# A change to a kernel

A Trainium2 kernel in Tile for eight cores. Each change is traced through the code before it is run; then its result is given, and at the end why.

## The inputs

From the reference program:

~~~python
D_MODEL = 1024
BATCH = 1
SEQ = 256
DEPTH = 1
N_MEM = 256
MEM_HEADS = 4
MEM_HEAD_DIM = 128
MEM_WIDTH = MEM_HEADS * MEM_HEAD_DIM
GDN_HEADS = 4
GDN_HEAD_DIM = 128
GDN_WIDTH = GDN_HEADS * GDN_HEAD_DIM
GDN_CONV = 4
GDN_CHUNK = 64
CONV_WIDTH = 512
SHORT_CONV = 3
N_BRANCH = 3
N_EXPERTS = 32
TOP_K = 4
D_FF_EXPERT = 1024
SWIGLU_LIMIT = 7.0
SWIGLU_ALPHA = 1.702
MOE_BLOCK = 256
LN_EPS = 1e-5
RMS_EPS = 1e-6
DEEPNORM_ALPHA = (2 * DEPTH) ** 0.25
DEEPNORM_BETA = (8 * DEPTH) ** -0.25
IN_SPLIT_SIZES = (3 * GDN_WIDTH, GDN_HEADS, GDN_HEADS, GDN_WIDTH,
                  CONV_WIDTH, CONV_WIDTH, CONV_WIDTH, MEM_WIDTH, N_BRANCH * D_MODEL)
D_IN_PROJ = 3 * GDN_WIDTH + 2 * GDN_HEADS + GDN_WIDTH + 3 * CONV_WIDTH + MEM_WIDTH + N_BRANCH * D_MODEL
kernel_name = 'hybrid_gdn_shortconv_memxattn_moe_deepnorm'
_drawn_inputs = setup_float32
def setup_float32(seed: int = 0) -> dict:
    key = jax.random.key(0)
    ks = jax.random.split(key, 24)
    f32 = jnp.float32
    L = DEPTH
    def nrm(k, shape, scale):
        return jax.random.normal(k, shape, f32) * scale
    dt = jnp.exp(jax.random.uniform(ks[7], (L, GDN_HEADS), f32, float(np.log(1e-3)), float(np.log(1e-1))))
    return {
        'x': nrm(ks[0], (BATCH, SEQ, D_MODEL), 1.0),
        'mem': nrm(ks[1], (BATCH, N_MEM, D_MODEL), 1.0),
        'ln0_g': 1.0 + nrm(ks[2], (D_MODEL,), 0.02),
        'ln0_b': nrm(ks[3], (D_MODEL,), 0.02),
        'w_in': nrm(ks[4], (L, D_MODEL, D_IN_PROJ), D_MODEL ** -0.5),
        'conv_qkv': nrm(ks[5], (L, GDN_CONV, 3 * GDN_WIDTH), GDN_CONV ** -0.5),
        'conv_mix': nrm(ks[6], (L, SHORT_CONV, CONV_WIDTH), SHORT_CONV ** -0.5),
        'a_log': jnp.log(jax.random.uniform(ks[8], (L, GDN_HEADS), f32, 1.0, 16.0)),
        'dt_bias': dt + jnp.log(-jnp.expm1(-dt)),
        'gdn_norm': 1.0 + nrm(ks[9], (L, GDN_HEAD_DIM), 0.02),
        'w_mem_kv': nrm(ks[10], (L, D_MODEL, 2 * MEM_WIDTH), D_MODEL ** -0.5),
        'w_br': nrm(ks[11], (L, N_BRANCH, GDN_WIDTH, D_MODEL), GDN_WIDTH ** -0.5),
        'w_o': nrm(ks[12], (L, D_MODEL, D_MODEL), DEEPNORM_BETA * D_MODEL ** -0.5),
        'ln1_g': 1.0 + nrm(ks[13], (L, D_MODEL), 0.02),
        'ln1_b': nrm(ks[14], (L, D_MODEL), 0.02),
        'w_router': nrm(ks[15], (L, D_MODEL, N_EXPERTS), D_MODEL ** -0.5),
        'b_router': nrm(ks[16], (L, N_EXPERTS), 0.01),
        'w_gate_up': nrm(ks[17], (L, N_EXPERTS, D_MODEL, 2 * D_FF_EXPERT), D_MODEL ** -0.5),
        'b_gate_up': nrm(ks[18], (L, N_EXPERTS, 2 * D_FF_EXPERT), 0.01),
        'w_down': nrm(ks[19], (L, N_EXPERTS, D_FF_EXPERT, D_MODEL), DEEPNORM_BETA * D_FF_EXPERT ** -0.5),
        'b_down': nrm(ks[20], (L, N_EXPERTS, D_MODEL), 0.01),
        'ln2_g': 1.0 + nrm(ks[21], (L, D_MODEL), 0.02),
        'ln2_b': nrm(ks[22], (L, D_MODEL), 0.02),
    }
def setup_float32(seed=0):
    import zlib
    import numpy as np
    out = dict(_drawn_inputs(seed))
    spreads = {}
    factors = {'gdn_norm': 4.293,
     'b_router': 2.933,
     'b_gate_up': 8.0,
     'b_down': 8.0,
     'ln2_g': 2.751,
     'ln2_b': 2.828}
    for name, (base, spread) in spreads.items():
        noise = np.random.default_rng([zlib.crc32(name.encode()), seed]).standard_normal(out[name].shape)
        drawn = base * np.exp(spread * noise) if base else spread * noise
        out[name] = __import__('jax').numpy.asarray(drawn.astype(out[name].dtype))
    for name, factor in factors.items():
        out[name] = (out[name] * factor).astype(out[name].dtype)
    return out
def setup_inputs():
    return {k: jnp.asarray(v).astype(jnp.bfloat16) for k, v in setup_float32(0).items()}
~~~

## The kernel

This version passes the check below. Parts that the changes do not touch are left out, as marked.

~~~python
from contextlib import ExitStack
import ml_dtypes
import numpy as np
import concourse.bass as bass
from concourse import mybir
ACT = mybir.ActivationFunctionType
ALU = mybir.AluOpType
AX = mybir.AxisListType
BF = mybir.dt.bfloat16
F32 = mybir.dt.float32
ALPHA = 2.0 ** 0.25
G8 = [list(range(8))]
SLOTS = 64
NW = 15
EXP_SET, LN_SET = 0, 6
def input_shard_spec():
    c = ("core_a", "core_b", "hbm")
    return {
        "w_br": (None, None, None, c),
        "w_o": (None, None, c),
        "w_gate_up": (None, c, None, None),
        "b_gate_up": (None, c, None),
        "w_down": (None, c, None, None),
        "b_down": (None, c, None),
    }
def _consts():
    i = np.arange(128)
    J, I = i[:, None], i[None, :]
    same = (J // 64) == (I // 64)
    cols = [
        J == I,
        same & (J <= I),
        same & (J < I),
        same & (J > I),
        (J // 2 == I // 2) & (J < I),
        (J // 2 == I // 2) & (J > I),
    ]
    for s in (2, 4, 8, 16, 32):
        cols.append((J // s == I // s + 1) & ((I // s) % 2 == 0))
    cols.append(J < I)
    cols.append(same)
    cols.append(((J // 4) == (I // 4)) / 4.0)
    h, a, q = J // 64, (J % 64) // 2, J % 2
    cols.append(I == a * 4 + h * 2 + q)
    return np.concatenate([np.asarray(c, np.float32) for c in cols], axis=1).astype(ml_dtypes.bfloat16)
def _rows():
    r = np.zeros((9, 512), np.float32)
    for j in range(8):
        r[j, j * 64 : j * 64 + 64] = 1.0
    r[8, 0:64] = np.arange(64) - 256.0
    return r.astype(ml_dtypes.bfloat16)
def kernel(tc, ins, outs):
    nc = tc.nc
    v, s, g, pe = nc.vector, nc.scalar, nc.gpsimd, nc.tensor
    pid = nc.partition_id()
    hd = pid // 2
    th = pid % 2
    cdata = _consts()
    cdram = nc.inline_tensor(cdata, name="kconsts")
    ncc = cdata.shape[1]
    rdram = nc.inline_tensor(_rows(), name="kconstrows")
    hs = bass.ds(th * 128, 128)
    def sync_dep(a, b):
        tc.add_manual_dep(
            a.ins, b.ins.name,
            mybir.DependencyInfo(mybir.DependencyClass.Sync, mybir.DependencyReason.DATA),
            reason="prefetch pacing",
        )
    def order_dep(a, b):
        tc.add_manual_dep(
            a.ins, b.ins.name,
            mybir.DependencyInfo(mybir.DependencyClass.NoSync, mybir.DependencyReason.DATA),
            reason="engine order",
        )
        return a
    tab_prev = []
    def in_table_order(inst):
        if tab_prev:
            tc.add_manual_dep(
                inst.ins, tab_prev[-1].ins.name,
                mybir.DependencyInfo(mybir.DependencyClass.NoSync, mybir.DependencyReason.DATA),
                reason="activation table order",
            )
        tab_prev.append(inst)
        return inst
    def act_set(i):
        return in_table_order(s.add_instruction(mybir.InstLoadActFuncSet(
            act_func_set_id=i, name=nc.get_next_instruction_name(), engine=mybir.EngineType.Activation)))
    def tact(*args, **kw):
        return in_table_order(s.activation(*args, **kw))
    keepo = tc.keep_in_program_order
# ... lines 92 to 96 left out
    ):
        def bankA(dt=F32):
            return psA.tile([128, 512] if dt == F32 else [128, 1024], dt, name="pa", tag="pa")
        def bankB(dt=F32):
            return psB.tile([128, 512] if dt == F32 else [128, 1024], dt, name="pb", tag="pb")
        phase = ExitStack()
        cur = [phase.enter_context(tc.sbuf_pool(name="early", bufs=1))]
        def kp(name, shape, dt=BF):
            return keepp.tile(shape, dt, name=name, tag=name)
        shared = {"mT": "u1", "outp": "u1", "xg": "u2", "fin": "u2", "nr": "u3", "rcv": "u3", "xn": "t1", "snd": "t1", "memT": "t1", "diff": "t2", "sq": "t2", "dmm": "t3", "nrm_r": "t3", "wrs": "t2", "wrt": "t3"}
        def sb(name, shape, dt=BF, bufs=None):
            return cur[0].tile(shape, dt, name=name, tag=shared.get(name, name), bufs=bufs)
        def keep_warm(n):
            wrm = bankB()
            for _ in range(n):
                keepo(pe.matmul(wrm[:, 0:256], lhsT=onesb[:, 0, :], rhs=onesb[:, 0:2, :].rearrange("p a b -> p (a b)"), start=True, stop=True))
        def bc2(ap, n):
            return ap.unsqueeze(1).to_broadcast([128, n, 128])
        def v2(p):
            return p[:, 0:256].rearrange("p (n i) -> p n i", n=2)
        onesb = kp("onesb", [128, 3, 128])
        v.memset(onesb[:, 0, :], 1.0)
        v.memset(onesb[:, 1:3, :], 1.0 / 128.0)
        epsc = kp("epsc", [128, 3], F32)
        for i, e_ in enumerate((1e-5, 4e-6, 128e-6)):
            v.memset(epsc[:, i : i + 1], e_)
        eps_ln, eps_l2, eps_rms = (epsc[:, i : i + 1] for i in range(3))
        act_set(LN_SET)
        w_in = ins["w_in"][0]
        wk8 = w_in.rearrange("(k p) c -> p k c", p=128)
        x_sb = sb("x_sb", [128, 2, 1024])
        nc.sync.dma_start(out=x_sb[:], in_=ins["x"][0].rearrange("(p n) d -> p n d", n=2))
        cst = kp("cst", [128, ncc])
        nc.scalar.dma_start(out=cst[:, 0:128], in_=cdram[:, 0:128])
        vec = sb("vec", [48, 128])
        nc.scalar.dma_start(out=vec[0:8, :], in_=ins["ln0_g"][:].rearrange("(k p) -> k p", p=128))
        nc.scalar.dma_start(out=vec[8:16, :], in_=ins["ln0_b"][:].rearrange("(k p) -> k p", p=128))
        wblk = wts.tile([128, 8, 512], BF, name="wch", tag="wch")
        c0 = pid * 512 + ((pid + 5) // 8) * 8
        flow = []
        for q in range(4):
            flow.append(nc.sync.dma_start(out=wblk[:, 2 * q : 2 * q + 2, :], in_=wk8[:, 2 * q : 2 * q + 2, bass.ds(c0, 512)]))
        g.dma_start(out=vec[16:24, :], in_=ins["ln1_g"][0].rearrange("(k p) -> k p", p=128))
        g.dma_start(out=vec[24:32, :], in_=ins["ln1_b"][0].rearrange("(k p) -> k p", p=128))
        cq = ins["conv_qkv"][0]
        for part in range(3):
            g.dma_start(out=vec[32 + part * 4 : 36 + part * 4, :], in_=cq[:, bass.ds(hd * 128 + part * 512, 128)])
        g.dma_start(out=vec[44:47, :], in_=ins["conv_mix"][0][:, bass.ds(hd * 128, 128)])
        g.dma_start(out=vec[47:48, :], in_=ins["gdn_norm"][:, :])
        wab = sb("wab", [128, 8, 8])
        nc.scalar.dma_start(out=wab[:], in_=wk8[:, :, 1536:1544])
        gpar = sb("gpar", [128, 2, 4])
        nc.scalar.dma_start(out=gpar[:, 0, :], in_=ins["a_log"][0].partition_broadcast(128))
        nc.scalar.dma_start(out=gpar[:, 1, :], in_=ins["dt_bias"][0].partition_broadcast(128))
        cst_d = nc.sync.dma_start(out=cst[:, 128:ncc], in_=cdram[:, 128:ncc])
        wgl = wts.tile([128, 8, 4, 128], BF, name="wch", tag="wch")
        def paced(d):
            sync_dep(d, flow[-4])
            flow.append(d)
        for part in range(3):
            for q in range(2):
                paced(nc.sync.dma_start(out=wgl[:, 4 * q : 4 * q + 4, part, :], in_=wk8[:, 4 * q : 4 * q + 4, bass.ds(pid * 128 + 4104 + part * 1024, 128)]))
        wmem = wts.tile([128, 2, 8, 256], BF, name="wch", tag="wch")
        mem_sb = wmem[:, 0].rearrange("p a b -> p (a b)").rearrange("p (n d) -> p n d", n=2)
# ... lines 161 to 163 left out
        mk8 = ins["w_mem_kv"][0].rearrange("(k p) c -> p k c", p=128)
        for part in range(2):
            for q in range(2):
                paced(nc.sync.dma_start(out=wmk[:, 4 * q : 4 * q + 4, part, :], in_=mk8[:, 4 * q : 4 * q + 4, bass.ds(hd * 128 + part * 512, 128)]))
        wbr = kp("wbr", [128, 12, 128])
        for b in range(3):
            paced(nc.sync.dma_start(out=wbr[:, 4 * b : 4 * b + 4, :], in_=ins["w_br"][0, b].rearrange("(k p) c -> p k c", p=128)))
        wo = kp("wo", [128, 8, 128])
        for q in range(2):
            paced(nc.sync.dma_start(out=wo[:, 4 * q : 4 * q + 4, :], in_=ins["w_o"][0][q * 512 : q * 512 + 512].rearrange("(k p) c -> p k c", p=128)))
        g0r = sb("g0r", [128, 2, 128])
        g.dma_start(out=g0r[:, 0, :], in_=ins["ln0_g"][bass.ds(pid * 128, 128)].partition_broadcast(128))
        g.dma_start(out=g0r[:, 1, :], in_=ins["ln0_b"][bass.ds(pid * 128, 128)].partition_broadcast(128))
        wr = sb("wr", [128, 8, 32])
        g.dma_start(out=wr[:], in_=ins["w_router"][0].rearrange("(p k) c -> p k c", p=128))
        wown = sb("wown", [128, 32])
        g.dma_start(out=wown[:], in_=ins["w_router"][0][bass.ds(pid * 128, 128), :])
        gb1 = sb("gb1", [128, 2, 8])
        g.dma_start(out=gb1[:, 0, :], in_=ins["ln1_g"][0].rearrange("(p k) -> p k", p=128))
        g.dma_start(out=gb1[:, 1, :], in_=ins["ln1_b"][0].rearrange("(p k) -> p k", p=128))
        brow = kp("brow", [128, 32])
        g.dma_start(out=brow[:], in_=ins["b_router"][0].partition_broadcast(128))
        bgu = kp("bgu", [8, 4, 2, 128])
        g.dma_start(out=bgu[:], in_=ins["b_gate_up"][0].rearrange("e (u j f) -> j e u f", u=2, j=8))
        bd8 = kp("bd8", [8, 512])
        g.dma_start(out=bd8[:], in_=rdram[0:8, :])
        iota = kp("iota", [128, 64])
        g.dma_start(out=iota[:], in_=rdram[8, 0:64].partition_broadcast(128))
        bdn = kp("bdn", [4, 1024])
        g.dma_start(out=bdn[:], in_=ins["b_down"][0])
        lrow = kp("lrow", [4, 512])
        g.dma_start(out=lrow[0:2, :], in_=ins["ln1_g"][0].rearrange("(h f) -> h f", h=2))
        g.dma_start(out=lrow[2:4, :], in_=ins["ln1_b"][0].rearrange("(h f) -> h f", h=2))
        ln2r = kp("ln2r", [128, 2, 256])
        for i, nm in enumerate(("ln2_g", "ln2_b")):
            g.dma_start(out=ln2r[:, i, :], in_=ins[nm][0].rearrange("(q f) -> q f", q=4).partition_broadcast(32))
        chunks = []
        dmas = list(flow)
        for e in range(4):
            gu8 = ins["w_gate_up"][0, e].rearrange("(k p) c -> p k c", p=128)
            dn8 = ins["w_down"][0, e].rearrange("(k p) c -> p k c", p=128)
            lst = []
            for src, c0 in ((gu8, 0), (gu8, 1024), (gu8, 512), (gu8, 1536), (dn8, 0), (dn8, 512)):
                t = wts.tile([128, 8, 512], BF, name="wch", tag="wch")
                for q in range(4):
                    d = nc.sync.dma_start(out=t[:, 2 * q : 2 * q + 2, :], in_=src[:, 2 * q : 2 * q + 2, c0 : c0 + 512])
                    sync_dep(d, dmas[-4])
                    dmas.append(d)
                lst.append(t)
            chunks.append(lst)
        def cm(i):
            return cst[:, i * 128 : (i + 1) * 128]
        ident, mUi, mUs, mLs, m1U, m1L = (cm(i) for i in range(6))
        mLv = [cm(6 + i) for i in range(5)]
        triS, blk, blkq, perm = cm(11), cm(12), cm(13), cm(14)
        warm = bankB()
        for _ in range(64):
            pe.matmul(warm[:, 0:128], lhsT=onesb[:, 0, :], rhs=onesb[:, 0, :], start=True, stop=True)
        st0 = sb("st0", [128, 2, 2, 6], F32)
        mv0 = sb("mv0", [128, 2, 2], F32)
        rs0 = sb("rs0", [128, 2, 2], F32)
# ... lines 225 to 238 left out
        for kk in range(2):
# ... lines 240 to 244 left out
            for k4 in range(4):
                k = kk * 4 + k4
                src = pt[:, k4 * 256 : (k4 + 1) * 256].rearrange("p (n t) -> p n t", n=2)
                dst = hT[:, k, :].rearrange("p (t n) -> p n t", n=2)
                if kk == 0:
                    v.tensor_scalar(dst, src, vcol[:, k : k + 1], vcol[:, 8 + k : 9 + k], ALU.mult, ALU.add)
                else:
                    s.activation(dst, src, ACT.Identity, bias=vcol[:, 8 + k : 9 + k], scale=vcol[:, k : k + 1])
        pv = bankA(BF)
        keepo(pe.transpose(pv[:, 0:48], vec[:], ident[0:48, 0:48]))
        keepo(v.tensor_copy(vcol[:, 16:48], pv[:, 16:48]))
        fcst = kp("fcst", [128, 4, 128], F32)
        for i, c in enumerate((ident, mUi, blk, blkq)):
            keepo(s.copy(fcst[:, i, :], c))
        identf, trif, blkf, blkqf = (fcst[:, i, :] for i in range(4))
        dg = sb("dg", [128, 15, 128])
        for i in (4, 5, 6, 7, 0, 1, 2, 3, 8, 9, 10, 11, 12, 13, 14):
            g.tensor_scalar(dg[:, i, :], ident, vcol[:, 32 + i : 33 + i], None, ALU.mult)
        ph = [bankA() for _ in range(4)]
        pab = [bankB(), bankB()]
        kord = (0, 4, 1, 5, 2, 6, 3, 7)
        for ki, k in enumerate(kord):
            for n in range(2):
                pe.matmul(pab[n][:, 0:8], lhsT=hT[:, k, n * 128 : (n + 1) * 128], rhs=wab[:, k, :], start=(ki == 0), stop=(ki == 7), skip_group_check=True)
# ... lines 269 to 289 left out
        with tc.collective(replica_groups=G8, shared_outs=[prj[:]], sems=1, stream="prj") as cc:
            (recv,) = cc.sems
            inc = cc.remote_dma_broadcast_einops(prj[:], snd[:], remote_sem=recv, rearrange="R p S f -> S p R f")
            cc.wait_inc(recv, inc, acquire=[prj[:]])
        tact(tt[:, 2, :], tt[:, 1, :], ACT.Exp, scale=-1.0)
        ea = sb("ea", [128, 1], F32)
# ... lines 296 to 305 left out
        def gate_mm(b):
            pgl[b] = bankB()
            for k in range(8):
                pe.matmul(pgl[b][:, 0:256], lhsT=wgl[:, k, b, :], rhs=hT[:, k, :], start=(k == 0), stop=(k == 7))
            tact(gate[:, b, :], pgl[b][:, 0:256], ACT.Tanh, scale=0.5)
# ... lines 311 to 341 left out
        for part in (1, 0, 2):
# ... lines 343 to 359 left out
        for part in (1, 0):
# ... lines 361 to 389 left out
        T = [sb(f"T{n}", [128, 128]) for n in range(2)]
        U = [sb(f"U{n}", [128, 128]) for n in range(2)]
        Y = [sb(f"Y{n}", [128, 128]) for n in range(2)]
# ... lines 393 to 411 left out
        vm = sb("vm", [128, 2, 128])
        sm = sb("sm", [128, 4], F32)
        pex = sb("pex", [128, 256])
        pT = sb("pT", [128, 2, 128])
        la = kp("la", [128, 2, 1024])
        vb, kbe, kend = sb("vb", [128, 2, 128]), sb("kbe", [128, 2, 128]), sb("kend", [128, 2, 128])
        def side_rows():
            pqk_ = pqk
            for n in range(2):
                sl = slice(n * 128, (n + 1) * 128)
                pe.matmul(pqk_[:, sl], lhsT=kn[:, sl], rhs=qn[:, sl], start=True, stop=True)
            v.tensor_tensor(qkT[:], v2(pqk_), dU[:], ALU.mult)
            pr = bankB(BF)
            for n in range(2):
                pe.transpose(pr[:, n * 128 : (n + 1) * 128], kn[:, n * 128 : (n + 1) * 128], ident)
                pe.transpose(pr[:, 256 + n * 128 : 384 + n * 128], yq[:, 2, n * 128 : (n + 1) * 128], ident)
            for n in range(2):
                krow = pr[:, n * 128 : (n + 1) * 128]
                s.activation(kbe[:, n, :], krow, ACT.Copy, scale=ecol[:, 0, n : n + 1])
                s.activation(kend[:, n, :], krow, ACT.Copy, scale=ecol[:, 1, n : n + 1])
                s.activation(vb[:, n, :], pr[:, 256 + n * 128 : 384 + n * 128], ACT.Copy, scale=ecol[:, 2, n : n + 1])
        def side_mem(kk):
            pt = bankB(BF)
            for k4 in range(4):
                k = kk * 4 + k4
                for n in range(2):
                    pe.transpose(pt[:, k4 * 256 + n * 128 : k4 * 256 + (n + 1) * 128], mem_sb[:, n, k * 128 : (k + 1) * 128], ident)
            s.copy(memT[:, kk * 4 : kk * 4 + 4, :].rearrange("p k m -> p (k m)"), pt[:])
        def side_km():
            pkm = bankB()
            for k in range(8):
                pe.matmul(pkm[:, 0:256], lhsT=wmk[:, k, 0, :], rhs=memT[:, k, :], start=(k == 0), stop=(k == 7))
            s.copy(kmT[:], pkm[:, 0:256])
        def side_sc():
            pss = bankB()
            pe.matmul(pss[:, 0:256], lhsT=qmT[:], rhs=kmT[:], start=True, stop=True)
            v.tensor_reduce(sm[:, 0:1], pss[:, 0:256], AX.X, ALU.max)
            v.tensor_scalar(sm[:, 1:2], sm[:, 0:1], -(128.0 ** -0.5), None, ALU.mult)
            tact(pex[:], pss[:, 0:256], ACT.Exp, bias=sm[:, 1:2], scale=128.0 ** -0.5, accum_out=sm[:, 2:3])
            v.reciprocal(sm[:, 3:4], sm[:, 2:3])
            g.tensor_scalar(pex[:], pex[:], sm[:, 3:4], None, ALU.mult)
        def side_vm():
            pvm = bankB()
            for n in range(2):
                for k in range(8):
                    pe.matmul(pvm[:, n * 128 : n * 128 + 128], lhsT=memT[:, k, n * 128 : (n + 1) * 128], rhs=wmk[:, k, 1, :], start=(k == 0), stop=(k == 7))
            s.copy(vm[:], v2(pvm))
        def side_conv():
            pcv = bankB()
            for sh in range(3):
                pe.matmul(pcv[:, sh:256], lhsT=dg[:, 14 - sh, :], rhs=upad[:, 0 : 256 - sh], start=(sh == 0), stop=(sh == 2), skip_group_check=True)
            v.tensor_tensor(ysend[:, 0, :], gbs[:], pcv[:, hs], ALU.mult)
        def side_pt():
            ppt = bankB(BF)
            for n in range(2):
                pe.transpose(ppt[:, n * 128 : (n + 1) * 128], pex[:, n * 128 : (n + 1) * 128], ident)
            s.copy(pT[:].rearrange("p n t -> p (n t)"), ppt[:, 0:256])
        def side_pv():
            pym = bankB()
            for n in range(2):
                pe.matmul(pym[:, 0:128], lhsT=vm[:, n, :], rhs=pT[:, n, :], start=(n == 0), stop=(n == 1))
            s.copy(ysend[:, 1, :], pym[:, 0:128])
        def side_la():
            pla = [bankA() for _ in range(4)]
            for i in range(4):
                pe.matmul(pla[i][:], lhsT=ident[0:4, i : i + 1].to_broadcast([4, 128]), rhs=lrow[:], start=True, stop=True)
            for i in range(4):
                dst = la[:, i // 2, (i % 2) * 512 : (i % 2) * 512 + 512]
                if i % 2:
                    keepo(v.tensor_scalar(dst, pla[i][:], ALPHA / 8.0, None, ALU.mult))
                else:
                    keepo(s.activation(dst, pla[i][:], ACT.Copy, scale=ALPHA / 8.0))
        g.tensor_tensor(upad[:], prj[:, 6, :], prj[:, 4, :], ALU.mult)
        g.tensor_copy(qmT[:], prj[:, 7, hs])
        g.tensor_copy(gbs[:], prj[:, 5, hs])
        hsl = kp("hsl", [128, 2, 128], F32)
        for n in range(2):
            order_dep(g.tensor_scalar(hsl[:, n, :], x_sb[:, n, bass.ds(pid * 128, 128)], mv0[:, n, 0:1], rs0[:, n, 0:1], ALU.subtract, ALU.mult), lm_last)
        g.tensor_tensor(hsl[:], hsl[:], bc2(g0r[:, 0, :], 2), ALU.mult)
        g.tensor_tensor(hsl[:], hsl[:], bc2(g0r[:, 1, :], 2), ALU.add)
        g.tensor_scalar(hsl[:], hsl[:], ALPHA, None, ALU.mult)
        hslT = kp("hslT", [128, 256], F32)
        crow = kp("crow", [128, 2, 32], F32)
        g1own = sb("g1own", [128, 1], F32)
        order_dep(g.tensor_copy(g1own[:], vcol[:, bass.ds(pid + 16, 1)]), lm_last)
        wro = kp("wro", [128, 32], F32)
        g.tensor_scalar(wro[:], wown[:], g1own[:], None, ALU.mult)
        def side_hslT():
            pht = bankB()
            for n in range(2):
                pe.transpose(pht[:, n * 128 : n * 128 + 128], hsl[:, n, :], identf)
            s.copy(hslT[:], pht[:, 0:256])
        def side_crow():
            pcr = bankB()
            for a in range(2):
                for k in range(8):
                    pe.matmul(pcr[:, a * 32 : a * 32 + 32], lhsT=gb1[:, a, k : k + 1].to_broadcast([128, 128]), rhs=wr[:, k, :], start=(k == 0), stop=(k == 7))
            s.copy(crow[:, 0, :], pcr[:, 0:32])
            s.copy(crow[:, 1, :], pcr[:, 32:64])
            g.tensor_tensor(crow[:, 1, :], crow[:, 1, :], brow[:], ALU.add)
        steps = [
            lambda: (side_rows(), side_mem(0)),
            lambda: (side_conv(), side_mem(1)),
            side_km,
            side_sc,
            side_vm,
        ]
        for i in range(5):
            bk = [bankA(), bankA()]
            bT = bankA() if i < 4 else None
            for n in range(2):
                pe.matmul(bk[n][:, 0:128], lhsT=Lm[:, i, n, :], rhs=U[n][:], start=True, stop=True)
# ... lines 524 to 574 left out
        with tc.collective(replica_groups=G8, shared_outs=[ybm[:]], sems=1, stream="ybm") as cc:
            (recv,) = cc.sems
            inc = cc.remote_dma_broadcast_einops(ybm[:], ysend[:], remote_sem=recv, repeat="R p b f -> S p R b f")
            cc.wait_inc(recv, inc, acquire=[ybm[:]])
        v.scalar_tensor_tensor(szg[:], zth[:], 1.0, prj[:, 3, hs], ALU.add, ALU.mult)
        g.tensor_scalar(szg[:], szg[:], vcol[:, 47:48], 0.5, ALU.mult, ALU.mult)
# ... lines 581 to 593 left out
        with tc.collective(replica_groups=G8, shared_outs=[ya[:]], sems=1, stream="ya") as cc:
            (recv,) = cc.sems
            inc = cc.remote_dma_broadcast_einops(ya[:], yasend[:], remote_sem=recv, repeat="R p f -> S p R f")
            cc.wait_inc(recv, inc, acquire=[ya[:]])
        keepo(v.tensor_scalar(gate[:], gate[:], 0.5, 0.5, ALU.mult, ALU.add))
        phase.close()
# ... lines 600 to 615 left out
        with tc.collective(replica_groups=G8, shared_outs=[mT[:]], sems=1, stream="mT") as cc:
            (recv,) = cc.sems
            inc = cc.remote_dma_broadcast_einops(mT[:], mgs[:], remote_sem=recv, repeat="R p f -> S p R f")
            cc.wait_inc(recv, inc, acquire=[mT[:]])
        pmt, pmx = bankA(), bankB()
        for k in range(8):
# ... lines 622 to 647 left out
        with tc.collective(replica_groups=G8, shared_outs=[rall[:]], sems=1, stream="rall") as cc:
            (recv,) = cc.sems
            inc = cc.remote_dma_broadcast_einops(rall[:], rsend[:], remote_sem=recv, repeat="R p n f -> S p R n f")
            cc.wait_inc(recv, inc, acquire=[rall[:]])
        tot = sb("tot", [128, 2, 34], F32)
        v.tensor_reduce(tot[:, :, 32:34], rall[:, :, :, 96:98].rearrange("p r n f -> p n f r"), AX.X, ALU.add)
# ... lines 654 to 683 left out
        v.tensor_scalar(mo[:], rep[:, :, ocs], -1.0e38, None, ALU.is_lt)
        ppo = bankA()
        pe.matmul(ppo[:, 0:4], lhsT=triS, rhs=mo[:, 0, :], start=True, stop=True)
        pe.matmul(ppo[:, 4:8], lhsT=onesb[:, 0, :], rhs=mo[:, 0, :], start=True, stop=False)
        pe.matmul(ppo[:, 4:8], lhsT=triS, rhs=mo[:, 1, :], start=False, stop=True)
        keep_warm(6)
        v.tensor_scalar(mk[:], rep[:], -1.0e38, None, ALU.is_lt)
        v.tensor_scalar(sums[:, :, 0], m8[:, :, 0], -1.0, None, ALU.mult)
        pos = sb("pos", [128, 8], F32)
        v.scalar_tensor_tensor(pos[:], mo[:].rearrange("p n e -> p (n e)"), -256.0, ppo[:, 0:8], ALU.mult, ALU.add)
        Sel = sb("Sel", [128, 8, SLOTS])
        v.tensor_tensor(Sel[:], iota[:].unsqueeze(1).to_broadcast([128, 8, SLOTS]), pos[:].unsqueeze(2).to_broadcast([128, 8, SLOTS]), ALU.is_equal)
        for n in range(2):
            tact(ex[:, n, :], lg[:, n, :], ACT.Exp, bias=sums[:, n, 0:1])
        act_set(EXP_SET)
        xg = sb("xg", [128, 8, 256])
        for kk in range(4):
            px = bankB() if kk % 2 else bankA()
            for k2 in range(2):
                k = kk * 2 + k2
                for n in range(2):
                    pe.matmul(px[:, k2 * 256 : k2 * 256 + 256], lhsT=nr[:, n, k * 128 : (k + 1) * 128], rhs=Sel[:, n * 4 : n * 4 + 4, :].rearrange("p e f -> p (e f)"), start=(n == 0), stop=(n == 1))
            for k2 in range(2):
                k = kk * 2 + k2
# ... lines 708 to 718 left out
        h1 = sb("h1", [128, 2, 1024])
# ... lines 720 to 722 left out
        SwT = sb("SwT", [128, 2, 256])
        wT4 = sb("wT4", [4, 256])
        def weights_T():
            pst = bankA(BF)
            for pr_ in range(2):
                for n in range(2):
                    keepo(pe.transpose(pst[:, pr_ * 256 + n * 128 : pr_ * 256 + n * 128 + 128], Sw[:, n * 4 + pr_ * 2 : n * 4 + pr_ * 2 + 2, :].rearrange("p e f -> p (e f)"), ident))
            s.copy(SwT[:].rearrange("p a t -> p (a t)"), pst[:, 0:512])
            pwt = bankA(BF)
            for n in range(2):
                pe.transpose(pwt[0:4, n * 128 : n * 128 + 128], won[:, n, :], ident)
            s.copy(wT4[:], pwt[0:4, 0:256])
        yal = sb("yal", [128, 2, 1024])
        yT = sb("yT", [128, 3, 8, 64])
        outp = sb("outp", [128, 2, 2, 512])
        rcv = sb("rcv", [128, 8, 256])
        def bias_bc(e, u, jj):
            return bguT[:, e, u, jj * 4 : jj * 4 + 4].unsqueeze(2).to_broadcast([128, 4, 64])
        state = {}
        def gate_up(e, jj):
            ch = chunks[e]
            if jj == 0:
                pgt, put = bankA(), bankA()
                gt = sb("gt", [128, 2, 256], F32)
                sg = sb("sg", [128, 2, 256], F32)
                ut = sb("ut", [128, 2, 256], F32)
                ht = sb("ht", [128, 8, 64], bufs=2)
                state[e] = (pgt, put, gt, sg, ut, ht)
                if e == 3:
                    for u, ps in ((0, pgt), (1, put)):
                        pe.matmul(ps[:], lhsT=bgu[:, e, u, :], rhs=bd8[:], start=True, stop=False, skip_group_check=True)
            pgt, put, gt, sg, ut, ht = state[e]
            for u, ps in ((0, pgt), (1, put)):
                wc = ch[jj * 2 + u]
                for j4 in range(4):
                    j = jj * 4 + j4
                    for k in range(8):
                        pe.matmul(ps[:, j * 64 : j * 64 + 64], lhsT=wc[:, k, j4 * 128 : j4 * 128 + 128], rhs=xg[:, k, e * 64 : e * 64 + 64], start=(e < 3 and k == 0), stop=(k == 7), skip_group_check=True)
            js = slice(jj * 256, jj * 256 + 256)
            gsrc, usrc = pgt[:, js], put[:, js]
            g3 = gt[:, jj, :].rearrange("p (j t) -> p j t", j=4)
            u3 = ut[:, jj, :].rearrange("p (j t) -> p j t", j=4)
            if e < 3:
                v.tensor_tensor(g3, gsrc.rearrange("p (j t) -> p j t", j=4), bias_bc(e, 0, jj), ALU.add)
                gsrc = gt[:, jj, :]
            v.tensor_scalar(gt[:, jj, :], gsrc, 7.0, None, ALU.min)
            tact(sg[:, jj, :], gt[:, jj, :], ACT.Tanh, scale=1.702 / 2)
            if e < 3:
                v.tensor_tensor(u3, usrc.rearrange("p (j t) -> p j t", j=4), bias_bc(e, 1, jj), ALU.add)
                usrc = ut[:, jj, :]
            v.tensor_scalar(ut[:, jj, :], usrc, -7.0, 7.0, ALU.max, ALU.min)
            v.scalar_tensor_tensor(ut[:, jj, :], ut[:, jj, :], 1.0, gt[:, jj, :], ALU.add, ALU.mult)
            v.tensor_scalar(sg[:, jj, :], sg[:, jj, :], 0.5, 0.5, ALU.mult, ALU.add)
            v.tensor_tensor(ht[:, jj * 4 : jj * 4 + 4, :].rearrange("p j t -> p (j t)"), ut[:, jj, :], sg[:, jj, :], ALU.mult)
        def down_T(e):
            ht = state[e][5]
            pyt = bankB()
            for hf in range(2):
                wc = chunks[e][4 + hf]
                for c4 in range(4):
                    cc = hf * 4 + c4
                    for j in range(8):
                        pe.matmul(pyt[:, cc * 64 : cc * 64 + 64], lhsT=wc[:, j, c4 * 128 : c4 * 128 + 128], rhs=ht[:, j, :], start=(j == 0), stop=(j == 7), skip_group_check=True)
            s.copy(yT[:, e, :, :], pyt[:].rearrange("p (c t) -> p c t", c=8))
        def rows_01():
            pyr = bankB(BF)
            for cc in range(8):
                for e2 in range(2):
                    pe.transpose(pyr[e2 * 64 : e2 * 64 + 64, cc * 128 : cc * 128 + 128], yT[:, e2, cc, :], ident)
            s.copy(yal[:, 0, :], pyr[:])
        def rows_2():
            pyr = bankB(BF)
            for cc in range(8):
                pe.transpose(pyr[0:64, cc * 128 : cc * 128 + 128], yT[:, 2, cc, :], ident)
            s.copy(yal[0:64, 1, :], pyr[0:64, :])
        gate_up(0, 0)
        gate_up(0, 1)
        gate_up(1, 0)
        down_T(0)
        weights_T()
        gate_up(1, 1)
        gate_up(2, 0)
        down_T(1)
        gate_up(2, 1)
        rows_01()
        gate_up(3, 0)
        down_T(2)
        gate_up(3, 1)
        rows_2()
        ht = state[3][5]
        for hf in range(2):
            cs = slice(hf * 512, hf * 512 + 512)
            py = bankB()
            wc = chunks[3][4 + hf]
            for j in range(8):
                pe.matmul(py[64:128, :], lhsT=ht[:, j, :], rhs=wc[:, j, :], start=(j == 0), stop=(j == 7))
            s.copy(yal[64:128, 1, cs], py[64:128, :])
            for n in range(2):
                po_ = bankA()
                ns = slice(n * 128, n * 128 + 128)
                pe.matmul(po_[:], lhsT=wT4[:, ns], rhs=bdn[:, cs], start=True, stop=False)
                pe.matmul(po_[:], lhsT=ident, rhs=h1[:, n, cs], start=False, stop=False)
                for pr_ in range(2):
                    pe.matmul(po_[:], lhsT=SwT[:, pr_, ns], rhs=yal[:, pr_, cs], start=False, stop=(pr_ == 1))
                if n == 0:
                    s.copy(outp[:, hf, n, :], po_[:])
                else:
                    v.tensor_copy(outp[:, hf, n, :], po_[:])
            dst = rcv[64 * hf : 64 * hf + 64]
            with tc.collective(replica_groups=G8, shared_outs=[dst], sems=1, stream=f"tail{hf}") as cc:
                (recv,) = cc.sems
                inc = cc.remote_dma_broadcast_einops(dst, outp[:, hf].rearrange("p t (q f) -> p t q f", q=2), remote_sem=recv, rearrange="R (S p) t q f -> S (p t q) R f", sizes={"S": 8})
                cc.wait_inc(recv, inc, acquire=[dst])
        act_set(LN_SET)
        keep_warm(14)
        pzz = bankB()
        for r in range(8):
            pe.matmul(pzz[:, 0:256], lhsT=perm, rhs=rcv[:, r, :], start=(r == 0), stop=(r == 7))
        fb = sb("fb", [128, 6], F32)
        fm = sb("fm", [128, 2], F32)
        fs = sb("fs", [128, 6], F32)
        v.bn_stats(fb[:], pzz[:, 0:256])
        v.bn_aggr(fm[:], fb[:])
        v.scalar_tensor_tensor(fm[:, 1:2], fm[:, 0:1], fm[:, 0:1], fm[:, 1:2], ALU.mult, ALU.add)
        pf = bankB()
        pe.matmul(pf[:, 0:2], lhsT=blkqf, rhs=fm[:], start=True, stop=True)
        v.tensor_copy(fs[:, 0:2], pf[:, 0:2])
        v.scalar_tensor_tensor(fs[:, 2:3], fs[:, 0:1], fs[:, 0:1], fs[:, 1:2], ALU.mult, ALU.subtract)
        v.tensor_scalar(fs[:, 3:4], fs[:, 2:3], -1.0, 0.0, ALU.mult, ALU.max)
        tact(fs[:, 4:5], fs[:, 3:4], ACT.Ln, bias=eps_ln)
        tact(fs[:, 5:6], fs[:, 4:5], ACT.Exp, scale=-0.5)
        zn = sb("zn", [128, 256], F32)
        v.scalar_tensor_tensor(zn[:], pzz[:, 0:256], fs[:, 0:1], ln2r[:, 0, :], ALU.subtract, ALU.mult)
        zo = sb("zo", [128, 256])
        v.scalar_tensor_tensor(zo[:], zn[:], fs[:, 5:6], ln2r[:, 1, :], ALU.mult, ALU.add)
        fin = sb("fin", [128, 8, 256])
        lo, hi = fin[0:64], fin[64:128]
        with tc.collective(replica_groups=G8, shared_outs=[lo, hi], sems=2, stream="fin") as cc:
            for part, sem in zip((lo, hi), cc.sems):
                src = zo[0:64, :] if part is lo else zo[64:128, :]
                inc = cc.remote_dma_broadcast_einops(part, src, remote_sem=sem, repeat="R p f -> S p R f")
            for part, sem in zip((lo, hi), cc.sems):
                cc.wait_inc(sem, inc, acquire=[part])
        ov = outs[0][0].rearrange("(r p) (q f) -> (p q) r f", r=8, q=4)
        nc.sync.dma_start(out=ov[0:64], in_=lo)
        nc.scalar.dma_start(out=ov[64:128], in_=hi)
        phase.close()
~~~

## The check

Each version is built for the chip and then run in the instruction-level simulator with its race detector on. The run must end, and the outputs must be finite and agree with the reference within bounds. A version can fail by a data race, a semaphore race, a deadlock, NaN or inf, wrong values, a read of memory that it has not written, or a refusal by the build. The simulator fills memory that was never written with NaN and refuses most reads of bytes that still belong to an earlier tile. Tile gives a tile its slot at its first write; tiles of one tag take their slots in the order in which the code first writes them, while other ready work may be reordered; a deadlock over slots is found when the kernel is built.

## Change 1, to the kernel above

~~~diff
--- before.py
+++ after.py
@@ -28,9 +28,7 @@
     J, I = i[:, None], i[None, :]
     same = (J // 64) == (I // 64)
     cols = [
-        J == I,
         same & (J <= I),
-        same & (J < I),
         same & (J > I),
         (J // 2 == I // 2) & (J < I),
         (J // 2 == I // 2) & (J > I),
@@ -39,15 +37,18 @@
         cols.append((J // s == I // s + 1) & ((I // s) % 2 == 0))
     cols.append(J < I)
     cols.append(same)
-    cols.append(((J // 4) == (I // 4)) / 4.0)
-    h, a, q = J // 64, (J % 64) // 2, J % 2
-    cols.append(I == a * 4 + h * 2 + q)
-    return np.concatenate([np.asarray(c, np.float32) for c in cols], axis=1).astype(ml_dtypes.bfloat16)
+    cols.append((J // 4) == (I // 4))
+    cols.append(np.arange(135)[None, :] == (J % 16) * 8 + 7)
+    return np.concatenate([np.asarray(c, np.uint8) for c in cols], axis=1)
+def _ident():
+    r = np.zeros((128, 192), np.float32)
+    r[:, 0:128] = np.eye(128)
+    r[:, 128:192] = np.arange(64) - 256.0
+    return r.astype(ml_dtypes.bfloat16)
 def _rows():
-    r = np.zeros((9, 512), np.float32)
+    r = np.zeros((8, 512), np.float32)
     for j in range(8):
         r[j, j * 64 : j * 64 + 64] = 1.0
-    r[8, 0:64] = np.arange(64) - 256.0
     return r.astype(ml_dtypes.bfloat16)
 def kernel(tc, ins, outs):
     nc = tc.nc
@@ -57,7 +58,9 @@
     th = pid % 2
     cdata = _consts()
     cdram = nc.inline_tensor(cdata, name="kconsts")
+    idram = nc.inline_tensor(_ident(), name="kident")
     ncc = cdata.shape[1]
+    U8 = mybir.dt.uint8
     rdram = nc.inline_tensor(_rows(), name="kconstrows")
     hs = bass.ds(th * 128, 128)
     def sync_dep(a, b):
@@ -126,8 +129,9 @@
         wk8 = w_in.rearrange("(k p) c -> p k c", p=128)
         x_sb = sb("x_sb", [128, 2, 1024])
         nc.sync.dma_start(out=x_sb[:], in_=ins["x"][0].rearrange("(p n) d -> p n d", n=2))
-        cst = kp("cst", [128, ncc])
-        nc.scalar.dma_start(out=cst[:, 0:128], in_=cdram[:, 0:128])
+        cid = kp("cid", [128, 192])
+        nc.scalar.dma_start(out=cid[:], in_=idram[:, :])
+        cst = kp("cst", [128, ncc], U8)
         vec = sb("vec", [48, 128])
         nc.scalar.dma_start(out=vec[0:8, :], in_=ins["ln0_g"][:].rearrange("(k p) -> k p", p=128))
         nc.scalar.dma_start(out=vec[8:16, :], in_=ins["ln0_b"][:].rearrange("(k p) -> k p", p=128))
@@ -148,7 +152,7 @@
         gpar = sb("gpar", [128, 2, 4])
         nc.scalar.dma_start(out=gpar[:, 0, :], in_=ins["a_log"][0].partition_broadcast(128))
         nc.scalar.dma_start(out=gpar[:, 1, :], in_=ins["dt_bias"][0].partition_broadcast(128))
-        cst_d = nc.sync.dma_start(out=cst[:, 128:ncc], in_=cdram[:, 128:ncc])
+        nc.sync.dma_start(out=cst[:], in_=cdram[:, :])
         wgl = wts.tile([128, 8, 4, 128], BF, name="wch", tag="wch")
         def paced(d):
             sync_dep(d, flow[-4])
@@ -171,9 +175,9 @@
         wo = kp("wo", [128, 8, 128])
         for q in range(2):
             paced(nc.sync.dma_start(out=wo[:, 4 * q : 4 * q + 4, :], in_=ins["w_o"][0][q * 512 : q * 512 + 512].rearrange("(k p) c -> p k c", p=128)))
-        g0r = sb("g0r", [128, 2, 128])
-        g.dma_start(out=g0r[:, 0, :], in_=ins["ln0_g"][bass.ds(pid * 128, 128)].partition_broadcast(128))
-        g.dma_start(out=g0r[:, 1, :], in_=ins["ln0_b"][bass.ds(pid * 128, 128)].partition_broadcast(128))
+        g0row = sb("g0row", [2, 128])
+        g.dma_start(out=g0row[0:1, :], in_=ins["ln0_g"][bass.ds(pid * 128, 128)].unsqueeze(0))
+        g.dma_start(out=g0row[1:2, :], in_=ins["ln0_b"][bass.ds(pid * 128, 128)].unsqueeze(0))
         wr = sb("wr", [128, 8, 32])
         g.dma_start(out=wr[:], in_=ins["w_router"][0].rearrange("(p k) c -> p k c", p=128))
         wown = sb("wown", [128, 32])
@@ -187,8 +191,7 @@
         g.dma_start(out=bgu[:], in_=ins["b_gate_up"][0].rearrange("e (u j f) -> j e u f", u=2, j=8))
         bd8 = kp("bd8", [8, 512])
         g.dma_start(out=bd8[:], in_=rdram[0:8, :])
-        iota = kp("iota", [128, 64])
-        g.dma_start(out=iota[:], in_=rdram[8, 0:64].partition_broadcast(128))
+        iota = cid[:, 128:192]
         bdn = kp("bdn", [4, 1024])
         g.dma_start(out=bdn[:], in_=ins["b_down"][0])
         lrow = kp("lrow", [4, 512])
@@ -206,16 +209,23 @@
             for src, c0 in ((gu8, 0), (gu8, 1024), (gu8, 512), (gu8, 1536), (dn8, 0), (dn8, 512)):
                 t = wts.tile([128, 8, 512], BF, name="wch", tag="wch")
                 for q in range(4):
-                    d = nc.sync.dma_start(out=t[:, 2 * q : 2 * q + 2, :], in_=src[:, 2 * q : 2 * q + 2, c0 : c0 + 512])
+                    if e == 3 and src is dn8 and c0 == 512:
+                        kq, cq_ = slice((q % 2) * 4, (q % 2) * 4 + 4), (q // 2) * 256
+                        d = nc.sync.dma_start(out=t[:, kq, cq_ : cq_ + 256], in_=src[:, kq, c0 + cq_ : c0 + cq_ + 256])
+                    else:
+                        d = nc.sync.dma_start(out=t[:, 2 * q : 2 * q + 2, :], in_=src[:, 2 * q : 2 * q + 2, c0 : c0 + 512])
                     sync_dep(d, dmas[-4])
                     dmas.append(d)
                 lst.append(t)
             chunks.append(lst)
         def cm(i):
             return cst[:, i * 128 : (i + 1) * 128]
-        ident, mUi, mUs, mLs, m1U, m1L = (cm(i) for i in range(6))
-        mLv = [cm(6 + i) for i in range(5)]
-        triS, blk, blkq, perm = cm(11), cm(12), cm(13), cm(14)
+        ident = cid[:, 0:128]
+        mUi, mLs, m1U, m1L = (cm(i) for i in range(4))
+        mLv = [cm(4 + i) for i in range(5)]
+        tri8, blk, blkq = cm(9), cm(10), cm(11)
+        triS = kp("triS", [128, 128])
+        bsel = kp("bsel", [128, 135])
         warm = bankB()
         for _ in range(64):
             pe.matmul(warm[:, 0:128], lhsT=onesb[:, 0, :], rhs=onesb[:, 0, :], start=True, stop=True)
@@ -255,7 +265,7 @@
         keepo(v.tensor_copy(vcol[:, 16:48], pv[:, 16:48]))
         fcst = kp("fcst", [128, 4, 128], F32)
         for i, c in enumerate((ident, mUi, blk, blkq)):
-            keepo(s.copy(fcst[:, i, :], c))
+            keepo(s.activation(fcst[:, i, :], c, ACT.Copy, scale=0.25 if i == 3 else 1.0))
         identf, trif, blkf, blkqf = (fcst[:, i, :] for i in range(4))
         dg = sb("dg", [128, 15, 128])
         for i in (4, 5, 6, 7, 0, 1, 2, 3, 8, 9, 10, 11, 12, 13, 14):
@@ -415,6 +425,14 @@
         pT = sb("pT", [128, 2, 128])
         la = kp("la", [128, 2, 1024])
         vb, kbe, kend = sb("vb", [128, 2, 128]), sb("kbe", [128, 2, 128]), sb("kend", [128, 2, 128])
+        def side_g0r():
+            pgr = bankB()
+            for i in range(2):
+                pe.matmul(pgr[:, i * 128 : i * 128 + 128], lhsT=ident[0:2, i : i + 1].to_broadcast([2, 128]), rhs=g0row[:], start=True, stop=True)
+            s.copy(g0r[:].rearrange("p a b -> p (a b)"), pgr[:, 0:256])
+            g.tensor_tensor(hsl[:], hsl[:], bc2(g0r[:, 0, :], 2), ALU.mult)
+            g.tensor_tensor(hsl[:], hsl[:], bc2(g0r[:, 1, :], 2), ALU.add)
+            g.tensor_scalar(hsl[:], hsl[:], ALPHA, None, ALU.mult)
         def side_rows():
             pqk_ = pqk
             for n in range(2):
@@ -484,12 +502,10 @@
         g.tensor_tensor(upad[:], prj[:, 6, :], prj[:, 4, :], ALU.mult)
         g.tensor_copy(qmT[:], prj[:, 7, hs])
         g.tensor_copy(gbs[:], prj[:, 5, hs])
+        g0r = sb("g0r", [128, 2, 128])
         hsl = kp("hsl", [128, 2, 128], F32)
         for n in range(2):
             order_dep(g.tensor_scalar(hsl[:, n, :], x_sb[:, n, bass.ds(pid * 128, 128)], mv0[:, n, 0:1], rs0[:, n, 0:1], ALU.subtract, ALU.mult), lm_last)
-        g.tensor_tensor(hsl[:], hsl[:], bc2(g0r[:, 0, :], 2), ALU.mult)
-        g.tensor_tensor(hsl[:], hsl[:], bc2(g0r[:, 1, :], 2), ALU.add)
-        g.tensor_scalar(hsl[:], hsl[:], ALPHA, None, ALU.mult)
         hslT = kp("hslT", [128, 256], F32)
         crow = kp("crow", [128, 2, 32], F32)
         g1own = sb("g1own", [128, 1], F32)
@@ -508,9 +524,11 @@
                     pe.matmul(pcr[:, a * 32 : a * 32 + 32], lhsT=gb1[:, a, k : k + 1].to_broadcast([128, 128]), rhs=wr[:, k, :], start=(k == 0), stop=(k == 7))
             s.copy(crow[:, 0, :], pcr[:, 0:32])
             s.copy(crow[:, 1, :], pcr[:, 32:64])
-            g.tensor_tensor(crow[:, 1, :], crow[:, 1, :], brow[:], ALU.add)
+            crow_op = g.tensor_tensor(crow[:, 1, :], crow[:, 1, :], brow[:], ALU.add)
+            order_dep(g.tensor_copy(triS[:], tri8), crow_op)
+            order_dep(g.tensor_copy(bsel[:], cst[:, 1536:1671]), crow_op)
         steps = [
-            lambda: (side_rows(), side_mem(0)),
+            lambda: (side_rows(), side_g0r(), side_mem(0)),
             lambda: (side_conv(), side_mem(1)),
             side_km,
             side_sc,
@@ -692,7 +710,7 @@
         pos = sb("pos", [128, 8], F32)
         v.scalar_tensor_tensor(pos[:], mo[:].rearrange("p n e -> p (n e)"), -256.0, ppo[:, 0:8], ALU.mult, ALU.add)
         Sel = sb("Sel", [128, 8, SLOTS])
-        v.tensor_tensor(Sel[:], iota[:].unsqueeze(1).to_broadcast([128, 8, SLOTS]), pos[:].unsqueeze(2).to_broadcast([128, 8, SLOTS]), ALU.is_equal)
+        v.tensor_tensor(Sel[:], iota.unsqueeze(1).to_broadcast([128, 8, SLOTS]), pos[:].unsqueeze(2).to_broadcast([128, 8, SLOTS]), ALU.is_equal)
         for n in range(2):
             tact(ex[:, n, :], lg[:, n, :], ACT.Exp, bias=sums[:, n, 0:1])
         act_set(EXP_SET)
@@ -734,8 +752,8 @@
             s.copy(wT4[:], pwt[0:4, 0:256])
         yal = sb("yal", [128, 2, 1024])
         yT = sb("yT", [128, 3, 8, 64])
-        outp = sb("outp", [128, 2, 2, 512])
-        rcv = sb("rcv", [128, 8, 256])
+        outp = sb("outp", [128, 2048])
+        rcv = sb("rcv", [128, 2048])
         def bias_bc(e, u, jj):
             return bguT[:, e, u, jj * 4 : jj * 4 + 4].unsqueeze(2).to_broadcast([128, 4, 64])
         state = {}
@@ -795,6 +813,16 @@
             for cc in range(8):
                 pe.transpose(pyr[0:64, cc * 128 : cc * 128 + 128], yT[:, 2, cc, :], ident)
             s.copy(yal[0:64, 1, :], pyr[0:64, :])
+        def base():
+            for n in range(2):
+                ns = slice(n * 128, n * 128 + 128)
+                for hf in range(2):
+                    cs = slice(hf * 512, hf * 512 + 512)
+                    pbs = bankB()
+                    pe.matmul(pbs[:], lhsT=wT4[:, ns], rhs=bdn[:, cs], start=True, stop=False)
+                    pe.matmul(pbs[:], lhsT=ident, rhs=h1[:, n, cs], start=False, stop=False)
+                    pe.matmul(pbs[:], lhsT=SwT[:, 0, ns], rhs=yal[:, 0, cs], start=False, stop=True)
+                    s.copy(h1[:, n, cs], pbs[:])
         gate_up(0, 0)
         gate_up(0, 1)
         gate_up(1, 0)
@@ -805,39 +833,55 @@
         down_T(1)
         gate_up(2, 1)
         rows_01()
+        base()
         gate_up(3, 0)
         down_T(2)
         gate_up(3, 1)
         rows_2()
         ht = state[3][5]
-        for hf in range(2):
-            cs = slice(hf * 512, hf * 512 + 512)
+        blocks = ((0, 512), (512, 256), (768, 256))
+        def close_block(b):
+            c0, w = blocks[b]
             py = bankB()
-            wc = chunks[3][4 + hf]
+            wc = chunks[3][4 + c0 // 512]
             for j in range(8):
-                pe.matmul(py[64:128, :], lhsT=ht[:, j, :], rhs=wc[:, j, :], start=(j == 0), stop=(j == 7))
-            s.copy(yal[64:128, 1, cs], py[64:128, :])
-            for n in range(2):
+                keepo(pe.matmul(py[64:128, 0:w], lhsT=ht[:, j, :], rhs=wc[:, j, c0 % 512 : c0 % 512 + w], start=(j == 0), stop=(j == 7)))
+                if (b == 0 and j in (1, 3, 5)) or (b > 0 and j == 3):
+                    keep_warm(2)
+            s.copy(yal[64:128, 1, c0 : c0 + w], py[64:128, 0:w])
+            if b < 2:
+                keep_warm(3)
+            ov_ = outp[:, 2 * c0 : 2 * c0 + 2 * w].rearrange("p (t f) -> p t f", t=2)
+            if w == 256:
                 po_ = bankA()
-                ns = slice(n * 128, n * 128 + 128)
-                pe.matmul(po_[:], lhsT=wT4[:, ns], rhs=bdn[:, cs], start=True, stop=False)
-                pe.matmul(po_[:], lhsT=ident, rhs=h1[:, n, cs], start=False, stop=False)
-                for pr_ in range(2):
-                    pe.matmul(po_[:], lhsT=SwT[:, pr_, ns], rhs=yal[:, pr_, cs], start=False, stop=(pr_ == 1))
-                if n == 0:
-                    s.copy(outp[:, hf, n, :], po_[:])
-                else:
-                    v.tensor_copy(outp[:, hf, n, :], po_[:])
-            dst = rcv[64 * hf : 64 * hf + 64]
-            with tc.collective(replica_groups=G8, shared_outs=[dst], sems=1, stream=f"tail{hf}") as cc:
+                pov = po_[:].rearrange("p (t f) -> p t f", t=2)
+            for n in range(2):
+                if w == 512:
+                    po_ = bankA()
+                dst = pov[:, n, :] if w == 256 else po_[:]
+                keepo(pe.matmul(dst, lhsT=SwT[:, 1, n * 128 : n * 128 + 128], rhs=yal[:, 1, c0 : c0 + w], start=True, stop=True))
+                if w == 512:
+                    v.tensor_tensor(ov_[:, n, :], po_[:], h1[:, n, c0 : c0 + w], ALU.add)
+            if w == 256:
+                v.tensor_tensor(ov_, pov, h1[:, :, c0 : c0 + w], ALU.add)
+            dst = rcv[:, 2 * c0 : 2 * c0 + 2 * w]
+            with tc.collective(replica_groups=G8, shared_outs=[dst], sems=1, stream=f"tail{b}") as cc:
                 (recv,) = cc.sems
-                inc = cc.remote_dma_broadcast_einops(dst, outp[:, hf].rearrange("p t (q f) -> p t q f", q=2), remote_sem=recv, rearrange="R (S p) t q f -> S (p t q) R f", sizes={"S": 8})
+                inc = cc.remote_dma_broadcast_einops(dst, outp[:, 2 * c0 : 2 * c0 + 2 * w], remote_sem=recv, rearrange="R (S p) f -> S (R p) f", sizes={"S": 8})
                 cc.wait_inc(recv, inc, acquire=[dst])
+        for b in range(3):
+            close_block(b)
         act_set(LN_SET)
-        keep_warm(14)
         pzz = bankB()
-        for r in range(8):
-            pe.matmul(pzz[:, 0:256], lhsT=perm, rhs=rcv[:, r, :], start=(r == 0), stop=(r == 7))
+        parts = [(t, q, t * 512 + q * 256) for q in range(2) for t in range(2)]
+        parts += [(t, q, q * 512 + t * 256) for q in (2, 3) for t in range(2)]
+        for i, (t, q, c) in enumerate(parts):
+            if q == 2 and t == 0:
+                keep_warm(4)
+            if q == 3 and t == 0:
+                keep_warm(8)
+            o_ = 7 - (4 * t + q)
+            keepo(pe.matmul(pzz[:, 0:256], lhsT=bsel[:, o_ : o_ + 128], rhs=rcv[:, c : c + 256], start=(i == 0), stop=(i == 7)))
         fb = sb("fb", [128, 6], F32)
         fm = sb("fm", [128, 2], F32)
         fs = sb("fs", [128, 6], F32)
@@ -852,18 +896,17 @@
         tact(fs[:, 4:5], fs[:, 3:4], ACT.Ln, bias=eps_ln)
         tact(fs[:, 5:6], fs[:, 4:5], ACT.Exp, scale=-0.5)
         zn = sb("zn", [128, 256], F32)
-        v.scalar_tensor_tensor(zn[:], pzz[:, 0:256], fs[:, 0:1], ln2r[:, 0, :], ALU.subtract, ALU.mult)
+        keepo(v.scalar_tensor_tensor(zn[:], pzz[:, 0:256], fs[:, 0:1], ln2r[:, 0, :], ALU.subtract, ALU.mult))
         zo = sb("zo", [128, 256])
         v.scalar_tensor_tensor(zo[:], zn[:], fs[:, 5:6], ln2r[:, 1, :], ALU.mult, ALU.add)
         fin = sb("fin", [128, 8, 256])
-        lo, hi = fin[0:64], fin[64:128]
-        with tc.collective(replica_groups=G8, shared_outs=[lo, hi], sems=2, stream="fin") as cc:
-            for part, sem in zip((lo, hi), cc.sems):
-                src = zo[0:64, :] if part is lo else zo[64:128, :]
-                inc = cc.remote_dma_broadcast_einops(part, src, remote_sem=sem, repeat="R p f -> S p R f")
-            for part, sem in zip((lo, hi), cc.sems):
-                cc.wait_inc(sem, inc, acquire=[part])
+        qs = [fin[32 * i : 32 * i + 32] for i in range(4)]
+        with tc.collective(replica_groups=G8, shared_outs=qs, sems=4, stream="fin") as cc:
+            for i, sem in enumerate(cc.sems):
+                inc = cc.remote_dma_broadcast_einops(qs[i], zo[32 * i : 32 * i + 32, :], remote_sem=sem, repeat="R p f -> S p R f")
+            for i, sem in enumerate(cc.sems):
+                cc.wait_inc(sem, inc, acquire=[qs[i]])
         ov = outs[0][0].rearrange("(r p) (q f) -> (p q) r f", r=8, q=4)
-        nc.sync.dma_start(out=ov[0:64], in_=lo)
-        nc.scalar.dma_start(out=ov[64:128], in_=hi)
+        for i in range(4):
+            (nc.sync if i % 2 == 0 else nc.scalar).dma_start(out=ov[32 * i : 32 * i + 32], in_=qs[i])
         phase.close()
~~~

### Trace

1. The diff, in order.
   - `_consts` becomes uint8. It loses `J == I`, `J < I` within blocks and the permutation, makes `blkq` 0/1, and gains a 135-wide selector.
   - `_ident` holds the identity and the iota in bf16; `_rows` loses row 8.
   - `cid` [128,192] is new, `cst` is uint8 and loads in one DMA, and the name `cst_d` goes.
   - `g0r` is built on chip from `g0row` [2,128].
   - The last down chunk loads in column halves.
   - `triS` and `bsel` are new tiles, written in `side_crow`.
   - `fcst` uses `activation` with a scale.
   - `side_g0r` takes a bankB tile and the three `hsl` operations.
   - `outp` and `rcv` are flat [128,2048].
   - `base()` folds part of the sum into `h1`.
   - The tail runs in three blocks with three streams.
   - `pzz` uses `bsel`, `zn` is kept in order, and `fin` uses four semaphores and four stores.

2. Constant indices. The masks are 0 `mUi`, 1 `mLs`, 2 `m1U`, 3 `m1L`, 4 to 8 `mLv`, 9 `tri8`, 10 `blk`, 11 `blkq`. Twelve blocks of 128 end at 1536, and 1536+135 = 1671 = `ncc`, so `cst[:, 1536:1671]` is exactly the selector. Among printed lines, `mUs`, `perm` and `cst_d` have no reader left. Lines left out might name them or give a uint8 mask to TensorE; that cannot be decided from print. The printed TensorE operands are `ident` from bf16 `cid`, bf16 `triS` and `bsel`, and fp32 `fcst` slices.

3. `fcst`. The loop covers `(ident, mUi, blk, blkq)`, and i == 3 gets scale 0.25, so `blkqf` again holds 1/4. The engine computes `func(scale * in + bias)` in fp32, so the 0/1 bytes convert exactly. Writer: `nc.sync.dma_start(out=cst[:], in_=cdram[:, :])`, traced earlier. The values agree with the old ones.

4. `iota`. Columns 128 to 191 of `cid` hold -256 to -193, all exact in bf16. The DMA fills all 192 columns. `Sel` now calls `iota.unsqueeze(1)` on a slice, which is an access pattern as `iota[:]` was. The shape [128,8,64] stands.

5. `triS` and `bsel`. Are they written before use? `order_dep(g.tensor_copy(triS[:], tri8), crow_op)` adds a dependency of the copy on `crow_op`, the same direction as `sync_dep(d, flow[-4])`. Both are GpSimd instructions on SBUF only. The call of `side_crow` lies in a left-out line; it is also the only printed writer of `crow`. Readers are `ppo` and `pzz`, both traced after the early phase closes, while `side_crow` reads `wr` and `gb1` of that phase. Both new tiles come from `keepp`, so they outlive it.

6. `side_g0r`. For i = 0 the stationary operand is `ident[0:2, 0:1]` broadcast to [2,128], which is 1 on partition 0 and 0 on partition 1. Output columns 0:128 are therefore row 0 on all partitions. For i = 1, columns 128:256 are row 1. Both rows of `g0row` are written by the two DMAs. The second `start=True` in the bank clears written-bits, not data, as the Trainium skill's PSUM page states, and the first group is already complete. The tile `g0r` exists as a name before the `steps` loop can run the function, as does `hsl`.

7. Does anything read `hsl` before the moved multiplies? The printed reader is `side_hslT`, whose call is left out. The moved operations sit in step 0 of `steps`. A call before that step would read unscaled rows; none is printed. GpSimd reads `g0r` from SBUF, not from PSUM, so the engine is legal.

8. Chunk load. For e = 3, `dn8`, c0 = 512: q=0 covers k 0:4 and columns 0:256; q=1 k 4:8 and 0:256; q=2 k 0:4 and 256:512; q=3 k 4:8 and 256:512. All 8×512 cells are written once. `sync_dep` and `dmas` continue unchanged.

9. `base()`. Each round runs three matmuls, `start` on the first and `stop` on the third, then `s.copy(h1[:, n, cs], pbs[:])`. `weights_T()` has already written `SwT` and `wT4`, and `rows_01()` has written all of `yal[:, 0, :]`. The copy overwrites only the (n, cs) region that its own group read. The final sum `SwT[:,1]·yal[:,1]` plus `h1` is the same four terms. One more bf16 rounding of `h1` is of the size of the old rounding into `outp`.

10. Block 0: c0 = 0, w = 512, chunk 4. `py[64:128, 0:512]` accumulates j = 0 to 7, with `keep_warm(2)` after 1, 3 and 5. Could the warm tiles starve on bankB while `py` is open and `keepo` fixes the order? `py` takes one slot, and three warm tiles follow before j = 7. The pool depth is in a left-out line. With four slots even strict rotation gives `py` slot 0 and the warm tiles 1, 2, 3; the fourth warm tile comes after the copy of `py` and needs only that copy, which needs only earlier matmuls. The slots page describes a free pool, where two slots suffice since an unread warm tile is released after its own matmuls. Only strict rotation with three or fewer slots would lock. `ph` and `pla` hold four bankA tiles, so eight banks leave at most four for bankB. No lock follows from print.

11. Do warm matmuls disturb the open group? They write a different tile, hence a different bank, and the zero region of a `first_mm` is one bank. `py` keeps its bits.

12. Blocks 1 and 2: chunk 5, columns 0:256 and 256:512, `yal` columns 512:768 and 768:1024. One bankA tile takes n = 0 in columns 0:256 and n = 1 in 256:512. The second `start` clears bits only; both groups have one matmul, so nothing accumulates after it. `v.tensor_tensor(ov_, pov, h1[:, :, c0 : c0 + w], ALU.add)` has one PSUM input, and shapes [128,2,256] match. Rows 0:64 of `yal[:, 1]` come from `rows_2()`.

13. Buffer columns. Block 0 uses 0:1024 with t stride 512, block 1 uses 1024:1536 and block 2 uses 1536:2048, both with t stride 256. `parts` gives q=0, t=1: 512; q=1, t=0: 256; q=2, t=1: 1280; q=3, t=0: 1536; q=3, t=1: 1792. Each is the right 256-column piece.

14. Exchange and selector. `R (S p) f -> S (R p) f` with S = 8 gives p = 16; partition R*16+p holds sender R's row. `bsel` is 1 at column (J%16)*8+7. The slice from 7-(4t+q) puts it at output p*8+4t+q. The last slice, t=1, q=3, starts at 0; the first starts at 7 and ends at 135. The old `perm` gave a*4+h*2+q with a = 2p+t, which is the same row. All eight senders are summed through J.

15. Is landing R in the partition dimension legal? The slice is contiguous along dim 0, 16 partitions per sender, which suits the rule that partitions come from dim 0. Whether the collective helper takes a grouped `(R p)` target is not shown; the Trainium skill does not say.

16. Semaphores. Each tail block has its own stream and its own `recv`, so one block's arrivals cannot satisfy another's wait. `fin` pairs `qs[i]` with semaphore i, and the waits use the common `inc` of four equal-sized transfers. Every `pzz` matmul reads columns acquired by its block's wait.

17. `pzz` stays open across `keep_warm(4)` and `keep_warm(8)`, in separate banks, so two bankB slots suffice here. The output views `ov[32*i : 32*i+32]` match `qs[i]`, [32,8,256], and the four cover all 128 rows.

18. Space. `keepp` loses 3840+128 bytes per partition and gains 1671+384+256+270 = 2581; the early pool gains 256. The total falls.

19. Weighing. No printed line yields a fault. The riskiest new access is the read of `rcv` through `bsel` after the rewritten exchange; it closes on `o_ = 7 - (4 * t + q)` together with `cc.wait_inc(recv, inc, acquire=[dst])`. What remains open is names, calls and mask uses in left-out lines, the depth of bankB, and acceptance of the `(R p)` form. The forecast is a pass.

Verdict before the run: it passes the check (chance of passing: 77 in 100).

### Result

The version passed the check.

## Why change 1 passed

A near version read memory that it had not written, or went out of bounds:

~~~text
concourse.bass_interp.WorkerFailure: Worker process crashed during simulation: 1 (exit code 1), 2 (exit code 1), 3 (exit code 1), 4 (exit code 1), 5 (exit code 1), 6 (exit code 1), 7 (exit code 1), 8 (exit code 1)
Worker 1 raised RuntimeError: Attempt to read data for sbuf tensor g0r_706 (id: 121) accessed memory that's uninitialized
(The other workers' errors are in this exception's `raised`, and on stderr.)
~~~

From that version to this one (the hunks that bear on the fault; 7 others are left out):

~~~diff
--- before.py
+++ after.py
@@ -431,4 +431,7 @@
                 pe.matmul(pgr[:, i * 128 : i * 128 + 128], lhsT=ident[0:2, i : i + 1].to_broadcast([2, 128]), rhs=g0row[:], start=True, stop=True)
             s.copy(g0r[:].rearrange("p a b -> p (a b)"), pgr[:, 0:256])
+            g.tensor_tensor(hsl[:], hsl[:], bc2(g0r[:, 0, :], 2), ALU.mult)
+            g.tensor_tensor(hsl[:], hsl[:], bc2(g0r[:, 1, :], 2), ALU.add)
+            g.tensor_scalar(hsl[:], hsl[:], ALPHA, None, ALU.mult)
         def side_rows():
             pqk_ = pqk
@@ -504,7 +507,4 @@
         for n in range(2):
             order_dep(g.tensor_scalar(hsl[:, n, :], x_sb[:, n, bass.ds(pid * 128, 128)], mv0[:, n, 0:1], rs0[:, n, 0:1], ALU.subtract, ALU.mult), lm_last)
-        g.tensor_tensor(hsl[:], hsl[:], bc2(g0r[:, 0, :], 2), ALU.mult)
-        g.tensor_tensor(hsl[:], hsl[:], bc2(g0r[:, 1, :], 2), ALU.add)
-        g.tensor_scalar(hsl[:], hsl[:], ALPHA, None, ALU.mult)
         hslT = kp("hslT", [128, 256], F32)
         crow = kp("crow", [128, 2, 32], F32)
~~~

The easiest place to break was the new on-chip `g0r`. It used to be filled by two DMAs; now its only printed writer is `s.copy(g0r[:].rearrange("p a b -> p (a b)"), pgr[:, 0:256])` inside `side_g0r`. That function runs only when the first entry of `steps`, `side_rows(), side_g0r(), side_mem(0)`, is called.

The near version kept the multiply and the add that read `g0r`, and the `ALPHA` scaling, at top level, right after the first `hsl` writes and above the definition of `steps`. Those reads were traced before the copy existed, so Tile had no earlier write to order them behind. The message names the tile: `g0r_706 ... accessed memory that's uninitialized`.

The deciding rule comes from the message and the code: Tile by itself orders a read behind a write only if that write is traced first, and the simulator refuses most reads of unwritten memory, these GpSimd reads of `g0r` among them.

The passing version puts all three `hsl` operations in `side_g0r` after the copy. Each read of `g0r` then follows its write, and Tile supplies the wait between ScalarE and GpSimd. Seven other hunks between the two versions are not printed, but the message names `g0r`, and the printed hunks move exactly its reads.

The trace in hindsight. The forecast was right. Steps 6 and 7 reached the decisive place: step 6 closed the row selection and the existence of the names, and step 7 asked about early readers of `hsl`. Neither stated that the copy into `g0r` is traced before the multiply and the add that read it, and step 19 put the main risk on `rcv` and `bsel` instead.



Steps 2, 5, 7 and 15 left doubts on unprinted lines or on the helper. The pass settles for the simulator that no missing name is used, that `triS`, `bsel` and scaled `hsl` reach their readers, and that the `(R p)` form is accepted. Step 10's depth of bankB was partly a guess; the pass shows only that no deadlock was found.

To carry over. When a tile's fill moves from an early DMA into a helper that is called later, check that every read of the tile is traced after the fill itself, not merely after the tile is named.
